# A change to a kernel

A Trainium2 kernel in Tile for eight cores. Each change is traced through the code before it is run; then its result is given, and at the end why.

## The inputs

From the reference program:

~~~python
D_MODEL = 1024
BATCH = 1
SEQ = 256
DEPTH = 2
CHUNK = 64
Q_BLOCK = 128
N_A_LAYERS = DEPTH // 2
N_B_LAYERS = DEPTH - N_A_LAYERS
DIFF_HEAD_DIM = 64
DIFF_V_DIM = 2 * DIFF_HEAD_DIM
DIFF_HEADS = D_MODEL // DIFF_V_DIM
DIFF_WIDTH = DIFF_HEADS * DIFF_V_DIM
MLA_NOPE_DIM = 128
MLA_ROPE_DIM = 64
MLA_V_DIM = 128
MLA_HEADS = D_MODEL // MLA_V_DIM
MLA_Q_RANK = 384
MLA_KV_RANK = 256
ROPE_BASE = 10000.0
N_EXPERTS = 32
N_GROUPS = 8
TOP_K = 2
EXPERT_FF = 256
NORM_EPS = 1e-5
DEEPNORM_ALPHA = (2 * DEPTH) ** 0.25
DEEPNORM_BETA = (8 * DEPTH) ** -0.25
kernel_name = 'hybrid_diffattn_mla_moe_deepnorm'
_drawn_inputs = setup_float32
def setup_float32(seed: int = 0) -> dict:
    key = jax.random.key(0)
    ks = jax.random.split(key, 19)
    d = D_MODEL
    def nrm(k, shape, scale):
        return jax.random.normal(k, shape, dtype=jnp.float32) * scale
    return {
        'x': nrm(ks[0], (BATCH, SEQ, d), 1.0),
        'diff_w_qkv': nrm(ks[1], (N_A_LAYERS, d, 3 * DIFF_WIDTH), d ** -0.5),
        'diff_lambda': nrm(ks[2], (N_A_LAYERS, 4, DIFF_HEAD_DIM), 0.1),
        'diff_subln_g': 1.0 + nrm(ks[3], (N_A_LAYERS, DIFF_V_DIM), 0.01),
        'diff_w_o': nrm(ks[4], (N_A_LAYERS, DIFF_WIDTH, d), DEEPNORM_BETA * DIFF_WIDTH ** -0.5),
        'mla_w_kv_a': nrm(ks[5], (d, MLA_KV_RANK + MLA_ROPE_DIM), d ** -0.5),
        'mla_kv_norm_g': 1.0 + nrm(ks[6], (MLA_KV_RANK,), 0.01),
        'mla_w_kv_b': nrm(ks[7], (MLA_KV_RANK, MLA_HEADS * (MLA_NOPE_DIM + MLA_V_DIM)), MLA_KV_RANK ** -0.5),
        'mla_w_q_a': nrm(ks[8], (N_B_LAYERS, d, MLA_Q_RANK), d ** -0.5),
        'mla_q_norm_g': 1.0 + nrm(ks[9], (N_B_LAYERS, MLA_Q_RANK), 0.01),
        'mla_w_q_b': nrm(ks[10], (N_B_LAYERS, MLA_Q_RANK, MLA_HEADS * (MLA_NOPE_DIM + MLA_ROPE_DIM)), MLA_Q_RANK ** -0.5),
        'mla_w_o': nrm(ks[11], (N_B_LAYERS, MLA_HEADS * MLA_V_DIM, d), DEEPNORM_BETA * (MLA_HEADS * MLA_V_DIM) ** -0.5),
        'router_w': nrm(ks[12], (d, N_EXPERTS), d ** -0.5),
        'router_b': nrm(ks[13], (N_EXPERTS,), 0.01),
        'moe_w_gate': nrm(ks[14], (DEPTH, N_EXPERTS, d, EXPERT_FF), d ** -0.5),
        'moe_w_up': nrm(ks[15], (DEPTH, N_EXPERTS, d, EXPERT_FF), d ** -0.5),
        'moe_w_down': nrm(ks[16], (DEPTH, N_EXPERTS, EXPERT_FF, d), DEEPNORM_BETA * EXPERT_FF ** -0.5),
        'ln_g': 1.0 + nrm(ks[17], (DEPTH, 2, d), 0.01),
        'ln_b': nrm(ks[18], (DEPTH, 2, d), 0.01),
    }
def setup_float32(seed=0):
    import zlib
    import numpy as np
    out = dict(_drawn_inputs(seed))
    spreads = {}
    factors = {'diff_subln_g': 8.0, 'mla_kv_norm_g': 8.0, 'mla_q_norm_g': 8.0}
    for name, (base, spread) in spreads.items():
        noise = np.random.default_rng([zlib.crc32(name.encode()), seed]).standard_normal(out[name].shape)
        drawn = base * np.exp(spread * noise) if base else spread * noise
        out[name] = jnp.asarray(drawn.astype(out[name].dtype))
    for name, factor in factors.items():
        out[name] = (out[name] * factor).astype(out[name].dtype)
    return out
def setup_inputs():
    return {k: jnp.asarray(v).astype(jnp.bfloat16) for k, v in setup_float32(0).items()}
~~~

## The kernel

This version passes the check below. Parts that the changes do not touch are left out, as marked.

~~~python
import math
import numpy as np
import ml_dtypes
import concourse.bass as bass
from concourse import mybir
F32 = mybir.dt.float32
BF = mybir.dt.bfloat16
F16 = mybir.dt.float16
U32 = mybir.dt.uint32
ACT = mybir.ActivationFunctionType
ALU = mybir.AluOpType
AX = mybir.AxisListType
EPS = 1e-5
ALPHA = 4.0 ** 0.25
LAM0 = 0.8 - 0.6 * math.exp(0.0)
QSCALE = 192.0 ** -0.5
GROUPS = [list(range(8))]
CAP = 64
# ... lines 19 to 45 left out
def kernel(tc, ins, outs):
# ... lines 47 to 50 left out
    ss = (p[:, None] % 64 == p[None, :] % 64).astype(np.float32)
    blk = (p[:, None] % 32 == p[None, :] % 32).astype(np.float32) / 1024
# ... lines 53 to 65 stand in the diff
        tc.sbuf_pool(name="work", bufs=1) as kp,
# ... lines 67 to 75 stand in the diff
            tc.add_manual_dep(a.ins, b.ins.name, mybir.DependencyInfo(kind, why))
        chain = []
        def pref(out, in_, gate=None, window=2):
            d = nc.sync.dma_start(out=out, in_=in_)
            if gate is not None:
                after(d, gate)
                if len(chain) >= window:
# ... lines 83 to 90 stand in the diff
            nc.sync.dma_start(out=xs[:, t], in_=xsrc[:, t])
        wqkv = [wp.tile([128, 8, 128], BF, name=f"wqkv{j}") for j in range(3)]
# ... lines 93 to 95 left out
        bias0 = wp.tile([128, 384], BF, name="bias0")
        nc.sync.dma_start(out=bias0[:], in_=biasd[bass.ds(pid_sp, 1)].rearrange("o p f -> p (o f)"))
        prow = wp.tile([96, 128], BF, name="prow")
# ... lines 99 to 101 left out
        lamt = wp.tile([128, 2, 2, 64], BF, name="lamt")
# ... lines 103 to 106 left out
        nc.sync.dma_start(out=prow[0:32, :], in_=ins["ln_g"].rearrange("l i (c p) -> (l i c) p", p=128))
        nc.sync.dma_start(out=prow[32:64, :], in_=ins["ln_b"].rearrange("l i (c p) -> (l i c) p", p=128))
# ... lines 109 to 114 stand in the diff
            nc.sync.dma_start(out=wo[:, 2 * i : 2 * i + 2], in_=wosrc[:, 2 * i : 2 * i + 2])
        rwb = wp.tile([128, 8, 32], BF, name="rwb")
# ... lines 117 to 120 left out
        for a, nm_ in enumerate(("ln_g", "ln_b")):
            src = ins[nm_].rearrange("l i (q f) -> q (l i) f", q=4)
            for q in range(4):
                nc.sync.dma_start(out=gbt[32 * q : 32 * q + 32, a], in_=src[q].partition_broadcast(32))
        def load_expert(l, e, gate=None):
            g = wp.tile([128, 8, 256], BF, name=f"wg{l}{e}", tag="wg", bufs=5)
            u = wp.tile([128, 8, 256], BF, name=f"wu{l}{e}", tag="wu", bufs=5)
            d = wp.tile([128, 2, 1024], BF, name=f"wd{l}{e}", tag="wd", bufs=5)
            pref(g[:], ins["moe_w_gate"][l, e].rearrange("(c p) f -> p c f", p=128), gate)
            pref(u[:], ins["moe_w_up"][l, e].rearrange("(c p) f -> p c f", p=128), gate)
            pref(d[:], ins["moe_w_down"][l, e].rearrange("(j p) d -> p j d", p=128), gate)
            return g, u, d
        moe0 = [load_expert(0, 0)]
        idf = c1[:, 0:128]
# ... lines 135 to 137 left out
        esh = wp.tile([128, 2, 32], F16, name="esh")
        nc.gpsimd.tensor_copy(out=esh[:].rearrange("p h t -> p (h t)"), in_=c1[:, 256:320])
        ones1 = wp.tile([128, 128], F32, name="ones1")
        nc.vector.memset(ones1[:], 1.0)
# ... lines 142 to 149 stand in the diff
        epst = eps3[:, 2:3]
# ... lines 151 to 162 stand in the diff
            for t in range(2):
                for cc in range(4):
                    c = half * 4 + cc
                    nc.tensor.transpose(pt[:, cc, t * 128 : (t + 1) * 128], xs[:, t, c * 128 : (c + 1) * 128], idb[:])
            if half == 0:
# ... lines 168 to 178 stand in the diff
            for c in range(8):
                nc.tensor.matmul(ps[:], wqkv[j][:, c, :], xT[:, c, :], start=(c == 0), stop=(c == 7))
        qT = ap.tile([128, 256], F32, name="qT")
        kT = ap.tile([128, 256], F32, name="kT")
        nc.scalar.mul(out=qT[:], in_=qps[:], mul=0.125)
        nc.vector.tensor_copy(out=kT[:], in_=kps[:])
        for t, (a, b) in enumerate(KR):
# ... lines 186 to 192 stand in the diff
            for c in range(8):
                nc.tensor.matmul(
# ... lines 195 to 210 stand in the diff
            return a.unsqueeze(2).to_broadcast([128, n, 32])
        def exchange(dst, src, **kw):
            with tc.collective(replica_groups=GROUPS, shared_outs=[dst], sems=1) as cc:
                (recv,) = cc.sems
                inc = cc.remote_dma_broadcast_einops(dst, src, remote_sem=recv, **kw)
                cc.wait_inc(recv, inc, acquire=[dst])
        def ln_stats(st):
            mv = psB((128, 3))
            nc.tensor.matmul(mv[:], blkf, st[:], start=True, stop=True)
            mvs = kp.tile([128, 3], F32, name="mvs")
            nc.vector.tensor_tensor(out=mvs[:], in0=mv[:], in1=eps3[:], op=ALU.add)
            var = kp.tile([128, 1], F32, name="var")
            nc.vector.scalar_tensor_tensor(
                out=var[:], in0=mvs[:, 0:1], scalar=mvs[:, 1:2], in1=mvs[:, 2:3], op0=ALU.mult, op1=ALU.add
            )
# ... lines 226 to 253 stand in the diff
                out=lg2[:], in0=lg1[:], scalar=rstd[0:32, 0:1], in1=brow[l][:], op0=ALU.mult, op1=ALU.add
            )
            zg = kp.tile([128, 256], F32, name="zg")
            nc.gpsimd.tensor_tensor(out=zg[:], in0=zn[:], in1=gbt[:, 0, 2 * l], op=ALU.mult)
            nc.gpsimd.tensor_tensor(out=x1h[:], in0=zg[:], in1=gbt[:, 1, 2 * l], op=ALU.add)
# ... lines 259 to 272 stand in the diff
                out=zn[:], in0=z[:], scalar1=mvs[:, 1:2], scalar2=rstd[:, 0:1], op0=ALU.add, op1=ALU.mult
            )
# ... lines 275 to 280 stand in the diff
            rs = kp.tile([32, 8, 8], F16, name="rs")
            th = kp.tile([32, 8, 4], F32, name="rth")
# ... lines 283 to 315 left out
            nc.vector.scalar_tensor_tensor(
# ... lines 317 to 322 left out
                accum_out=ssum[:],
# ... lines 324 to 331 left out
            with tc.collective(replica_groups=GROUPS, shared_outs=[xg[:], rr[:]], sems=2) as cc:
                sx, sr = cc.sems
                ix = cc.remote_dma_broadcast_einops(xg[:], x1h[:], remote_sem=sx, repeat="R (g t) f -> S (R t) g f", sizes={"g": 8})
# ... lines 335 to 342 stand in the diff
            off = kp.tile([128, 2], F32, name="off")
            nc.vector.tensor_scalar(out=off[:], in0=rr[:, :, 4], scalar1=-1024.0, scalar2=1024.0, op0=ALU.mult, op1=ALU.add)
            ps_ = kp.tile([128, 2], F32, name="ps_")
            nc.vector.tensor_tensor(out=ps_[:], in0=off[:], in1=pos[:, 0:2], op=ALU.add)
# ... lines 347 to 359 stand in the diff
                for half in range(2):
                    xp = psB((128, 4, CAP))
                    for cc_ in range(4):
                        c = half * 4 + cc_
                        for h in range(2):
# ... lines 365 to 371 stand in the diff
                    if half == 0:
                        nc.vector.tensor_copy(out=xc[:, 0:4], in_=xp[:])
# ... lines 374 to 376 left out
                for e in range(4):
                    for h in range(2):
# ... lines 379 to 394 stand in the diff
                    wg, wu, wd = weights[e]
                    gu = psB((128, 2, 2, CAP))
# ... lines 397 to 408 left out
                    sl = kp.tile([128, 2, CAP], F32, name="sl", bufs=2)
                    nc.vector.scalar_tensor_tensor(
# ... lines 411 to 474 stand in the diff
            )
            nc.vector.tensor_scalar(out=am[:, a:b], in0=P[:, 0, a:b], scalar1=sm[:, 2 * t : 2 * t + 1], scalar2=None, op0=ALU.mult)
            nc.vector.scalar_tensor_tensor(
                out=am[:, a:b], in0=P[:, 1, a:b], scalar=sm[:, 2 * t + 1 : 2 * t + 2], in1=am[:, a:b], op0=ALU.mult, op1=ALU.add
            )
            aTp = psB((128, 256))
# ... lines 481 to 493 stand in the diff
                nc.tensor.matmul(op_[:], aT[:, (t + k) * 128 : (t + k) * 128 + 128], v0[:, k, :], start=(k == 0), stop=(k == t))
# ... lines 495 to 516 stand in the diff
        )
        grw, grow, brow = [], [], []
        for l in range(2):
            gw = wp.tile([128, 8, 32], F32, name=f"grw{l}")
# ... lines 521 to 561 stand in the diff
        csh = wp.tile([128, 32], F32, name="csh")
# ... lines 563 to 579 stand in the diff
        ln_moe(x1, f0, 0, x2)
        wkr = wp.tile([128, 8, 128], BF, name="wkr")
# ... lines 582 to 588 left out
        x2T = psB((128, 256))
        for j in range(2):
            nc.tensor.transpose(x2T[:, j * 128 : (j + 1) * 128], x2[:, j * 128 : (j + 1) * 128], idf)
        x2T3 = x2T[:].rearrange("p (i t) -> p i t", i=8)
# ... lines 593 to 600 stand in the diff
        stat = [wqa[:, :, i * 128 : (i + 1) * 128] for i in range(3)]
# ... lines 602 to 618 left out
        krp = psB((128, 32))
# ... lines 620 to 622 left out
        lr = ap.tile([128, 64], F32, name="lr")
        ln = ap.tile([128, 5, 32], F32, name="ln")
        nc.gpsimd.tensor_tensor(out=ln[:], in0=lraw[:, 0:5], in1=bcc(par[:, 65:70], 5), op=ALU.mult)
        t_rt = nc.scalar.activation(out=lr[:], in_=lms[:], func=ACT.Sqrt, bias=epst)
        after(t_rt, pre, False)
# ... lines 628 to 652 stand in the diff
        for ch in range(2):
            for part in range(2):
# ... lines 655 to 661 stand in the diff
        for w in (wqb[:, :, 0:128], wqr[:]):
# ... lines 663 to 669 left out
        q1 = ap.tile([128, 256], F32, name="q1")
        nc.scalar.mul(out=q1[:], in_=qps1[0][:], mul=QSCALE)
        qr = ap.tile([128, 256], F32, name="qr")
        nc.vector.tensor_tensor(out=qr[:], in0=qps1[1][:], in1=csq, op=ALU.mult)
        ckc = ap.tile([128, 2, 8, 32], F16, name="ckc")
        for ch in range(2):
            nc.gpsimd.tensor_copy(out=ckc[:, ch], in_=lat_in(3 + ch, 0))
# ... lines 677 to 686 stand in the diff
                nc.tensor.matmul(
                    vp1[:, t, :], ckc[:, ch, 4 * t : 4 * t + 4].rearrange("p r t -> p (r t)"), wkvb[:, ch, 128:256], start=(ch == 0), stop=(ch == 1)
                )
        v1 = ap.tile([128, 2, 128], F16, name="v1")
        nm1 = ap.tile([128, 2], F32, name="nm1")
        sm1 = ap.tile([128, 2], F32, name="sm1")
        P1 = ap.tile([128, 384], F32, name="P1")
# ... lines 694 to 704 stand in the diff
            for k in range(a, b, 128):
# ... lines 706 to 737 stand in the diff
                out=out[0].rearrange("(r t) d -> t r d", r=8)[:, :, g * 256 : (g + 1) * 256],
                in_=og[32 * g : 32 * g + 32],
            )
~~~

## The check

Each version is built for the chip and then run in the instruction-level simulator with its race detector on. The run must end, and the outputs must be finite and agree with the reference within bounds. A version can fail by a data race, a semaphore race, a deadlock, NaN or inf, wrong values, a read of memory that it has not written, or a refusal by the build. The simulator fills memory that was never written with NaN and refuses most reads of bytes that still belong to an earlier tile. Tile gives a tile its slot at its first write; tiles of one tag take their slots in the order in which the code first writes them, while other ready work may be reordered; a deadlock over slots is found when the kernel is built.

## Change 1, to the kernel above

~~~diff
--- before.py
+++ after.py
@@ -53,13 +53,11 @@
     es = np.zeros((128, 2, 32), np.float32)
     for h in range(2):
         es[p, h, h * 16 + p % 16] = 1.0
-    idb_d = nc.inline_tensor(np.eye(128, dtype=np.float32).astype(ml_dtypes.bfloat16), name="idb_d")
     c1d = nc.inline_tensor(np.concatenate([np.eye(128, dtype=np.float32), blk, es.reshape(128, 64)], axis=1), name="c1d")
     c2d = nc.inline_tensor(np.concatenate([ss, cs * np.float32(QSCALE)], axis=1), name="c2d")
     biasd = nc.inline_tensor(_bias_table(), name="biasd")
     cshd = nc.inline_tensor(np.ascontiguousarray(cs.reshape(128, 8, 32).transpose(1, 0, 2)), name="cshd")
     pid_sp = nc.sync.partition_id()
-    pid_v = nc.vector.partition_id()
     with (
         tc.sbuf_pool(name="wts", bufs=1) as wp,
         tc.sbuf_pool(name="act", bufs=1) as ap,
@@ -67,9 +65,12 @@
         tc.psum_pool(name="ps", bufs=1) as pp,
     ):
         def psB(shape=(128, 512), dtype=F32):
-            return pp.tile(list(shape), dtype, name="psb", tag="B", bufs=4)
-        def psA():
-            return pp.tile([128, 4, 512], F32, name="psa", tag="A", bufs=1)
+            return pp.tile(list(shape), dtype, name="psb", tag="B", bufs=7)
+        def warm(src, n):
+            w = pp.tile([128, 512], F32, name="warm", tag="W", bufs=1)
+            f = src.shape[-1]
+            for _ in range(n):
+                nc.tensor.matmul(w[:, 0:f], onesh[:], src, start=True, stop=True, skip_group_check=True)
         def after(a, b, sync=True):
             kind = mybir.DependencyClass.Sync if sync else mybir.DependencyClass.NoSync
             why = mybir.DependencyReason.DATA if sync else mybir.DependencyReason.SCHED_ONLY
@@ -83,8 +84,14 @@
                     after(d, chain[-window])
             chain.append(d)
             return d
+        onesh = wp.tile([128, 128], F16, name="onesh")
+        nc.vector.memset(onesh[:], 1.0)
+        onesb = wp.tile([128, 128], BF, name="onesb")
+        nc.vector.memset(onesb[:], 1.0)
         idb = wp.tile([128, 128], BF, name="idb")
-        nc.scalar.dma_start(out=idb[:], in_=idb_d[:, :])
+        nc.gpsimd.affine_select(
+            out=idb[:], in_=onesb[:], pattern=[[1, 128]], compare_op=ALU.is_equal, fill=0.0, base=0, channel_multiplier=-1
+        )
         xs = ap.tile([128, 2, 1024], BF, name="xs")
         xsrc = ins["x"][0].rearrange("(t p) d -> p t d", p=128)
         for t in range(2):
@@ -109,6 +116,9 @@
         nc.sync.dma_start(out=prow[64:65, :], in_=ins["diff_subln_g"][:, :])
         nc.sync.dma_start(out=prow[65:68, :], in_=ins["mla_q_norm_g"][0].rearrange("(c p) -> c p", p=128))
         nc.sync.dma_start(out=prow[68:70, :], in_=ins["mla_kv_norm_g"].rearrange("(c p) -> c p", p=128))
+        xq = ap.tile([128, 256], BF, name="xq")
+        for q in range(4):
+            nc.sync.dma_start(out=xq[32 * q : 32 * q + 32, :], in_=ins["x"][0][bass.ds(pid_sp * 32, 32), q * 256 : q * 256 + 256])
         wo = wp.tile([128, 8, 1024], BF, name="wo0", tag="wo")
         wosrc = ins["diff_w_o"][0].rearrange("(h p) d -> p h d", p=128)
         for i in range(4):
@@ -142,8 +152,6 @@
         pm1 = wp.tile([128, 2], F32, name="pm1")
         nc.vector.memset(pm1[:, 0:1], 1.0)
         nc.vector.memset(pm1[:, 1:2], -1.0)
-        onesh = wp.tile([128, 128], F16, name="onesh")
-        nc.vector.memset(onesh[:], 1.0)
         eps3 = wp.tile([128, 3], F32, name="eps3")
         nc.vector.memset(eps3[:, 0:2], 0.0)
         nc.vector.memset(eps3[:, 2:3], EPS)
@@ -151,12 +159,13 @@
         mhalf = wp.tile([128, 1], F32, name="mhalf")
         nc.vector.memset(mhalf[:], -0.5)
         nc.scalar.preload_act_table_set("exp_and_others")
-        iota1 = wp.tile([128, CAP], F32, name="iota1")
-        nc.gpsimd.iota(iota1[:], [[1, CAP]], base=0, channel_multiplier=0, allow_small_or_imprecise_dtypes=True)
+        iota2 = wp.tile([128, 2 * CAP], F32, name="iota2")
+        nc.gpsimd.iota(iota2[:], [[0, 2], [1, CAP]], base=0, channel_multiplier=0, allow_small_or_imprecise_dtypes=True)
         tri = wp.tile([128, 128], F16, name="tri")
         nc.gpsimd.affine_select(
             out=tri[:], in_=onesh[:], pattern=[[1, 128]], compare_op=ALU.is_gt, fill=0.0, base=0, channel_multiplier=-1
         )
+        warm(onesh[:], 24)
         xT = ap.tile([128, 8, 256], BF, name="xT")
         for half in range(2):
             pt = psB((128, 4, 256), BF)
@@ -168,11 +177,11 @@
                 nc.vector.tensor_copy(out=xT[:, 0:4], in_=pt[:])
             else:
                 nc.scalar.copy(out=xT[:, 4:8], in_=pt[:])
-        S = psA()
+        S = [psB((128, 256)) for _ in range(4)]
         KR = [(0, 128), (128, 384)]
         for t, (a, b) in enumerate(KR):
             for cp in range(2):
-                nc.tensor.matmul(S[:, 2 * t + cp, 0 : b - a], idb[:], bias0[:, a:b], start=True, stop=False, skip_group_check=True)
+                nc.tensor.matmul(S[2 * t + cp][:, 0 : b - a], idb[:], bias0[:, a:b], start=True, stop=False, skip_group_check=True)
         qps = psB((128, 256))
         kps = psB((128, 256))
         for j, ps in ((0, qps), (1, kps)):
@@ -186,7 +195,7 @@
             for cp in range(2):
                 r = slice(cp * 64, cp * 64 + 64)
                 nc.tensor.matmul(
-                    S[:, 2 * t + cp, 0 : b - a], qT[r, t * 128 : (t + 1) * 128], kT[r, 0 : b - a], start=False, stop=True, skip_group_check=True
+                    S[2 * t + cp][:, 0 : b - a], qT[r, t * 128 : (t + 1) * 128], kT[r, 0 : b - a], start=False, stop=True, skip_group_check=True
                 )
         vp = psB((128, 2, 128))
         for t in range(2):
@@ -195,16 +204,6 @@
                     vp[:, t, :], xT[:, c, t * 128 : (t + 1) * 128], wqkv[2][:, c, :], start=(c == 0), stop=(c == 7)
                 )
         v0 = ap.tile([128, 2, 128], F32, name="v0")
-        lprod = ap.tile([128, 2, 64], F32, name="lprod")
-        nc.gpsimd.tensor_tensor(out=lprod[:], in0=lamt[:, :, 0, :], in1=lamt[:, :, 1, :], op=ALU.mult)
-        lsum = ap.tile([128, 2], F32, name="lsum")
-        nc.vector.tensor_reduce(out=lsum[:], in_=lprod[:], axis=AX.X, op=ALU.add)
-        lexp = ap.tile([128, 2], F32, name="lexp")
-        nc.scalar.activation(out=lexp[:], in_=lsum[:], func=ACT.Exp)
-        neglam = ap.tile([128, 1], F32, name="neglam")
-        nc.vector.tensor_scalar(
-            out=neglam[:], in0=lexp[:, 1:2], scalar1=lexp[:, 0:1], scalar2=-LAM0, op0=ALU.subtract, op1=ALU.add
-        )
         def bct(a, n=8):
             return a.unsqueeze(1).to_broadcast([128, n, 32])
         def bcc(a, n=8):
@@ -226,28 +225,34 @@
             rstd = kp.tile([128, 1], F32, name="rstd")
             nc.gpsimd.tensor_tensor(out=rstd[:], in0=var[:], in1=mhalf[:], op=ALU.pow)
             return mvs, rstd
-        def ln_attn(zT, l, x1, x1h):
-            zq = psB((128, 256))
+        def ln_z(x, ps, alpha_in1=None):
+            st = kp.tile([128, 3], F32, name="st")
+            z = kp.tile([128, 256], F32, name="z")
+            nc.vector.scalar_tensor_tensor(
+                out=z[:], in0=x[:], scalar=ALPHA, in1=ps[:], op0=ALU.mult, op1=ALU.add, accum_out=st[:, 0:1]
+            )
+            nc.gpsimd.tensor_scalar(out=st[:, 1:2], in0=st[:, 0:1], scalar1=-1.0, scalar2=None, op0=ALU.mult)
+            junk = kp.tile([128, 256], F32, name="junk")
+            nc.scalar.activation(out=junk[:], in_=z[:], func=ACT.Square, accum_out=st[:, 2:3])
+            return z, st
+        def ln_attn(x, ps, l, x1, x1h):
+            z, st = ln_z(x, ps)
+            zTp = psB((128, 8, 32))
             for j in range(2):
-                nc.tensor.transpose(zq[:, j * 128 : (j + 1) * 128], zT[:, 4 * j : 4 * j + 4, :].rearrange("p q t -> p (q t)"), idf)
-            sp = psB((128, 2))
-            for j in range(2):
-                nc.tensor.matmul(sp[:], zT[:, 4 * j : 4 * j + 4, :].rearrange("p q t -> p (q t)"), pm1[:], start=(j == 0), stop=(j == 1))
-            st = kp.tile([128, 3], F32, name="st")
-            nc.vector.tensor_copy(out=st[:, 0:2], in_=sp[:])
-            junk = kp.tile([128, 256], F32, name="junk")
-            nc.scalar.activation(out=junk[:], in_=zq[:], func=ACT.Square, accum_out=st[:, 2:3])
+                nc.tensor.transpose(zTp[:, 4 * j : 4 * j + 4, :].rearrange("p q t -> p (q t)"), z[:, j * 128 : (j + 1) * 128], idf)
+            zT = kp.tile([128, 8, 32], F32, name="zT")
+            nc.vector.tensor_copy(out=zT[:], in_=zTp[:])
+            mvs, rstd = ln_stats(st)
             L = psB((32, 32))
             for i in range(8):
                 nc.tensor.matmul(L[:], zT[:, i, :], grw[l][:, 2 * (i % 4) + i // 4, :], start=(i == 0), stop=(i == 7))
-            mvs, rstd = ln_stats(st)
+            zn = kp.tile([128, 256], F32, name="zn")
+            nc.vector.tensor_scalar(
+                out=zn[:], in0=z[:], scalar1=mvs[:, 1:2], scalar2=rstd[:, 0:1], op0=ALU.add, op1=ALU.mult
+            )
             lg1 = kp.tile([32, 32], F32, name="lg1")
             nc.vector.scalar_tensor_tensor(
                 out=lg1[:], in0=grow[l][:], scalar=mvs[0:32, 1:2], in1=L[:], op0=ALU.mult, op1=ALU.add
-            )
-            zn = kp.tile([128, 256], F32, name="zn")
-            nc.vector.tensor_scalar(
-                out=zn[:], in0=zq[:], scalar1=mvs[:, 1:2], scalar2=rstd[:, 0:1], op0=ALU.add, op1=ALU.mult
             )
             lg2 = kp.tile([32, 32], F32, name="lg2")
             nc.vector.scalar_tensor_tensor(
@@ -259,14 +264,7 @@
             nc.gpsimd.tensor_tensor(out=x1[:], in0=zg[:], in1=gbt[:, 1, 2 * l], op=ALU.add)
             return lg2
         def ln_moe(x1, f, l, dst):
-            st = kp.tile([128, 3], F32, name="st2")
-            z = kp.tile([128, 256], F32, name="z")
-            nc.vector.scalar_tensor_tensor(
-                out=z[:], in0=x1[:], scalar=ALPHA, in1=f[:], op0=ALU.mult, op1=ALU.add, accum_out=st[:, 0:1]
-            )
-            nc.gpsimd.tensor_scalar(out=st[:, 1:2], in0=st[:, 0:1], scalar1=-1.0, scalar2=None, op0=ALU.mult)
-            junk = kp.tile([128, 256], F32, name="junk")
-            nc.scalar.activation(out=junk[:], in_=z[:], func=ACT.Square, accum_out=st[:, 2:3])
+            z, st = ln_z(x1, f)
             mvs, rstd = ln_stats(st)
             zn = kp.tile([128, 256], F32, name="zn")
             nc.vector.tensor_scalar(
@@ -275,6 +273,16 @@
             zg = kp.tile([128, 256], F32, name="zg")
             nc.vector.tensor_tensor(out=zg[:], in0=zn[:], in1=gbt[:, 0, 2 * l + 1], op=ALU.mult)
             nc.vector.tensor_tensor(out=dst[:], in0=zg[:], in1=gbt[:, 1, 2 * l + 1], op=ALU.add)
+        def out_proj(zq, w, lhs):
+            first = None
+            for n, (h, o) in enumerate(lhs):
+                for q in range(4):
+                    m = nc.tensor.matmul(
+                        zq[32 * q : 32 * q + 32, :], o, w[:, h, q * 256 : q * 256 + 256],
+                        start=(n == 0), stop=(n == len(lhs) - 1), skip_group_check=True,
+                    )
+                    first = first or m
+            return first
         def moe(l, lgt, x1h, weights, on_arrival=None):
             xg = kp.tile([128, 8, 256], F16, name="xg")
             rr = kp.tile([128, 2, 8], F16, name="rr")
@@ -335,8 +343,9 @@
                 ir = cc.remote_dma_broadcast_einops(rr[:], rs[:], remote_sem=sr, rearrange="R (h t) S f -> S (R t) h f", sizes={"h": 2})
                 cc.wait_inc(sr, ir, acquire=[rr[:]])
                 cc.wait_inc(sx, ix, acquire=[xg[:]])
+            warm(x1h[:], 14)
             pos = psB((128, 4))
-            nc.tensor.matmul(pos[:, 0:2], tri[:], rr[:, :, 4], start=True, stop=False, skip_group_check=True)
+            g_rr = nc.tensor.matmul(pos[:, 0:2], tri[:], rr[:, :, 4], start=True, stop=False, skip_group_check=True)
             nc.tensor.matmul(pos[:, 1:2], onesh[:], rr[:, 0, 4:5], start=False, stop=True, skip_group_check=True)
             nc.tensor.matmul(pos[:, 2:3], onesh[:], rr[:, 0, 4:5], start=True, stop=False, skip_group_check=True)
             nc.tensor.matmul(pos[:, 2:3], onesh[:], rr[:, 1, 4:5], start=False, stop=True, skip_group_check=True)
@@ -347,13 +356,11 @@
             cnt = kp.tile([1, 1], mybir.dt.int32, name="cnt")
             fs = kp.tile([128, 2, 2, 512], F16, name="fs")
             def one_pass(k):
-                pk_ = ps_
                 if k:
-                    pk_ = kp.tile([128, 2], F32, name="pk_")
-                    nc.vector.tensor_scalar(out=pk_[:], in0=ps_[:], scalar1=float(-CAP * k), scalar2=None, op0=ALU.add)
-                pm = kp.tile([128, 2, CAP], F16, name="pm")
+                    nc.vector.tensor_scalar(out=ps_[:], in0=ps_[:], scalar1=float(-CAP), scalar2=None, op0=ALU.add)
+                pm = kp.tile([128, 2, 2 * CAP], F16, name="pm")
                 for h in range(2):
-                    nc.vector.tensor_scalar(out=pm[:, h], in0=iota1[:], scalar1=pk_[:, h : h + 1], scalar2=None, op0=ALU.is_equal)
+                    nc.vector.tensor_scalar(out=pm[:, h], in0=iota2[:], scalar1=ps_[:, h : h + 1], scalar2=None, op0=ALU.is_equal)
                 if k == 0:
                     nc.vector.tensor_copy(out=cnt[:], in_=pos[0:1, 2:3])
                 xc = kp.tile([128, 8, CAP], F16, name="xc")
@@ -365,7 +372,7 @@
                             nc.tensor.matmul(
                                 xp[:, cc_, :],
                                 xg[:, (c // 2) * 2 + h, (c % 2) * 128 : (c % 2) * 128 + 128],
-                                pm[:, h],
+                                pm[:, h, 0:CAP],
                                 start=(h == 0),
                                 stop=(h == 1),
                             )
@@ -379,16 +386,16 @@
                         nc.tensor.matmul(
                             wb[:, e, :],
                             rr[:, h, e : e + 1].to_broadcast([128, 128]),
-                            pm[:, h],
+                            pm[:, h, 0:CAP],
                             start=(h == 0),
                             stop=(h == 1),
                         )
                 wbs = kp.tile([128, 4, CAP], F32, name="wbs")
                 nc.scalar.copy(out=wbs[:], in_=wb[:])
-                pmt = psB((CAP, 2, 128), F16)
+                pmt = psB((128, 2, 128), F16)
                 for h in range(2):
                     nc.tensor.transpose(pmt[:, h], pm[:, h], idh[:])
-                pt = kp.tile([CAP, 2, 128], F16, name="pt")
+                pt = kp.tile([128, 2, 128], F16, name="pt")
                 nc.scalar.copy(out=pt[:], in_=pmt[:])
                 hs = kp.tile([128, 4, 2, CAP], F16, name="hs")
                 for e in range(4):
@@ -411,64 +418,82 @@
                         out=sl[:], in0=tt[:], scalar=1.0, in1=gu[:, 0], op0=ALU.add, op1=ALU.mult
                     )
                     nc.vector.tensor_tensor(out=hs[:, e], in0=sl[:], in1=uw[:], op=ALU.mult)
-                ys = kp.tile([CAP, 2, 512], F16, name="ys")
-                for n in range(2):
-                    yp = psB((CAP, 512))
+                ys = kp.tile([128, 512], F16, name="ys")
+                for a in range(2):
+                    yp = psB((128, 256))
                     for e in range(4):
                         for j in range(2):
+                            for n in range(2):
+                                nc.tensor.matmul(
+                                    yp[n * CAP : (n + 1) * CAP, :],
+                                    hs[:, e, j],
+                                    weights[e][2][:, j, n * 512 + a * 256 : n * 512 + a * 256 + 256],
+                                    start=(e == 0 and j == 0),
+                                    stop=(e == 3 and j == 1),
+                                )
+                    if a == 0:
+                        nc.vector.tensor_copy(out=ys[:, 0:256], in_=yp[:])
+                    else:
+                        nc.scalar.copy(out=ys[:, 256:512], in_=yp[:])
+                for a in range(2):
+                    fp = [psB((128, 2, 256)) for _ in range(2)]
+                    for h in range(2):
+                        for n in range(2):
                             nc.tensor.matmul(
-                                yp[:],
-                                hs[:, e, j],
-                                weights[e][2][:, j, n * 512 : (n + 1) * 512],
-                                start=(e == 0 and j == 0),
-                                stop=(e == 3 and j == 1),
+                                fp[n][:, h],
+                                pt[n * CAP : (n + 1) * CAP, h, :],
+                                ys[n * CAP : (n + 1) * CAP, a * 256 : a * 256 + 256],
+                                start=True,
+                                stop=True,
                             )
-                    if n == 0:
-                        nc.vector.tensor_copy(out=ys[:, n], in_=yp[:])
-                    else:
-                        nc.scalar.copy(out=ys[:, n], in_=yp[:])
-                fp = psA()
-                for n in range(2):
-                    for h in range(2):
-                        o = fp[:, n * 2 + h, :]
-                        nc.tensor.matmul(o, pt[:, h], ys[:, n], start=True, stop=True)
+                    for n in range(2):
+                        dst = fs[:, :, n, a * 256 : a * 256 + 256]
                         if k:
-                            nc.vector.tensor_tensor(out=fs[:, h, n], in0=fs[:, h, n], in1=o, op=ALU.add)
-                        elif h == 0:
-                            nc.vector.tensor_copy(out=fs[:, h, n], in_=o)
+                            nc.vector.tensor_tensor(out=dst, in0=dst, in1=fp[n][:], op=ALU.add)
+                        elif n == 0:
+                            nc.vector.tensor_copy(out=dst, in_=fp[n][:])
                         else:
-                            nc.scalar.copy(out=fs[:, h, n], in_=o)
-                return fs
+                            nc.scalar.copy(out=dst, in_=fp[n][:])
             one_pass(0)
             nreg = nc.values_load(cnt[0:1, 0:1], min_val=0, max_val=256)
             with tc.If(nreg > CAP):
-                for k in range(1, 256 // CAP):
-                    one_pass(k)
+                with tc.For_i(1, 256 // CAP, 1):
+                    one_pass(1)
             fr = kp.tile([128, 2, 1024], F16, name="fr")
             exchange(fr[:], fs[:].rearrange("p h n f -> p h (n f)"), rearrange="R (S t) h f -> S (R t) h f")
             fsum = psB((128, 256))
             first = None
-            for q in range(4):
-                for h in range(2):
+            for h in range(2):
+                for q in range(4):
                     m = nc.tensor.matmul(
-                        fsum[32 * q : 32 * q + 32, :], esh[:, h], fr[:, h, q * 256 : q * 256 + 256], start=(h == 0), stop=(h == 1)
+                        fsum[32 * q : 32 * q + 32, :], esh[:, h], fr[:, h, q * 256 : q * 256 + 256], start=(h == 0), stop=(h == 1), skip_group_check=True
                     )
                     first = first or m
-            return fsum, first
+            return fsum, first, g_rr
         nm = ap.tile([128, 4], F32, name="nm")
         sm = ap.tile([128, 4], F32, name="sm")
         P = ap.tile([128, 2, 384], F32, name="P")
         am = ap.tile([128, 384], F32, name="am")
         aT = ap.tile([128, 384], F32, name="aT")
         for t, (a, b) in enumerate(KR):
-            nc.vector.tensor_reduce(
-                out=nm[:, 2 * t : 2 * t + 2], in_=S[:, 2 * t : 2 * t + 2, 0 : b - a], axis=AX.X, op=ALU.max, negate=True
-            )
             for cp in range(2):
                 i = 2 * t + cp
+                nc.vector.tensor_reduce(out=nm[:, i : i + 1], in_=S[i][:, 0 : b - a], axis=AX.X, op=ALU.max, negate=True)
                 nc.scalar.activation(
-                    out=P[:, cp, a:b], in_=S[:, i, 0 : b - a], func=ACT.Exp, bias=nm[:, i : i + 1], accum_out=sm[:, i : i + 1]
+                    out=P[:, cp, a:b], in_=S[i][:, 0 : b - a], func=ACT.Exp, bias=nm[:, i : i + 1], accum_out=sm[:, i : i + 1]
                 )
+        lprod = ap.tile([128, 2, 64], F32, name="lprod")
+        nc.gpsimd.tensor_tensor(out=lprod[:], in0=lamt[:, :, 0, :], in1=lamt[:, :, 1, :], op=ALU.mult)
+        lsum = ap.tile([128, 2], F32, name="lsum")
+        nc.vector.tensor_reduce(out=lsum[:], in_=lprod[:], axis=AX.X, op=ALU.add)
+        lexp = ap.tile([128, 2], F32, name="lexp")
+        nc.scalar.activation(out=lexp[:], in_=lsum[:], func=ACT.Exp)
+        neglam = ap.tile([128, 1], F32, name="neglam")
+        nc.vector.tensor_scalar(
+            out=neglam[:], in0=lexp[:, 1:2], scalar1=lexp[:, 0:1], scalar2=-LAM0, op0=ALU.subtract, op1=ALU.add
+        )
+        nc.vector.tensor_copy(out=v0[:], in_=vp[:])
+        for t, (a, b) in enumerate(KR):
             nc.vector.reciprocal(out=sm[:, 2 * t : 2 * t + 2], in_=sm[:, 2 * t : 2 * t + 2])
             nc.vector.tensor_scalar(
                 out=sm[:, 2 * t + 1 : 2 * t + 2], in0=sm[:, 2 * t + 1 : 2 * t + 2], scalar1=neglam[:, 0:1], scalar2=None, op0=ALU.mult
@@ -481,13 +506,18 @@
             for k in range(a, b, 128):
                 nc.tensor.transpose(aTp[:, k - a : k - a + 128], am[:, k : k + 128], idf)
             nc.scalar.copy(out=aT[:, a:b], in_=aTp[:, 0 : b - a])
-            if t == 0:
-                nc.scalar.copy(out=v0[:], in_=vp[:])
+        par = wp.tile([128, 96], F32, name="par")
+        ppar = psB((128, 96), BF)
+        nc.tensor.transpose(ppar[:], prow[:], idb[0:96, 0:96])
+        nc.vector.tensor_copy(out=par[:], in_=ppar[:])
+        subg = wp.tile([128, 1], F32, name="subg")
+        nc.vector.tensor_scalar(out=subg[:], in0=par[:, 64:65], scalar1=1.0 - LAM0, scalar2=None, op0=ALU.mult)
         oss = ap.tile([128, 2], F32, name="oss")
         orstd = ap.tile([128, 2], F32, name="orstd")
         on = ap.tile([128, 2, 128], F32, name="on")
         ojunk = ap.tile([128, 128], F32, name="ojunk")
         oT = psB((128, 256))
+        ops = []
         for t in range(2):
             op_ = psB((128, 128))
             for k in range(t + 1):
@@ -495,22 +525,7 @@
             nc.scalar.activation(out=ojunk[:], in_=op_[:], func=ACT.Square, scale=128.0 ** -0.5, accum_out=oss[:, t : t + 1])
             nc.gpsimd.tensor_scalar(out=oss[:, t : t + 1], in0=oss[:, t : t + 1], scalar1=EPS, scalar2=None, op0=ALU.add)
             nc.gpsimd.tensor_tensor(out=orstd[:, t : t + 1], in0=oss[:, t : t + 1], in1=mhalf[:], op=ALU.pow)
-            nc.vector.tensor_scalar(out=on[:, t], in0=op_[:], scalar1=orstd[:, t : t + 1], scalar2=None, op0=ALU.mult)
-            nc.tensor.transpose(oT[:, t * 128 : (t + 1) * 128], on[:, t], idf)
-        par = wp.tile([128, 96], F32, name="par")
-        ppar = psB((128, 96), BF)
-        nc.tensor.transpose(ppar[:], prow[:], idb[0:96, 0:96])
-        nc.vector.tensor_copy(out=par[:], in_=ppar[:])
-        subg = wp.tile([128, 1], F32, name="subg")
-        nc.vector.tensor_scalar(out=subg[:], in0=par[:, 64:65], scalar1=1.0 - LAM0, scalar2=None, op0=ALU.mult)
-        osend = ap.tile([128, 8, 2, 32], F16, name="osend")
-        oT3 = oT[:].rearrange("p (s t) -> p s t", s=8)
-        nc.vector.tensor_scalar(out=osend[:, :, 0, :], in0=oT3, scalar1=subg[:, 0:1], scalar2=None, op0=ALU.mult)
-        nc.vector.scalar_tensor_tensor(
-            out=osend[:, :, 1, :], in0=oT3, scalar=subg[:, 0:1], in1=osend[:, :, 0, :], op0=ALU.mult, op1=ALU.subtract
-        )
-        orecv = ap.tile([128, 8, 64], F16, name="orecv")
-        exchange(orecv[:], osend[:].rearrange("p s h t -> p s (h t)"), rearrange="R p S f -> S p R f")
+            ops.append(op_)
         rbh = wp.tile([32, 8, 4], F32, name="rbh")
         nc.gpsimd.tensor_scalar(
             out=rbh[:].rearrange("p g e -> p (g e)"), in0=rb[:], scalar1=0.5, scalar2=None, op0=ALU.add
@@ -521,41 +536,36 @@
             nc.gpsimd.tensor_tensor(out=gw[:], in0=rwb[:], in1=bcc(par[:, l * 16 : l * 16 + 8]), op=ALU.mult)
             bw = kp.tile([128, 8, 32], F32, name="brw")
             nc.gpsimd.tensor_tensor(out=bw[:], in0=rwb[:], in1=bcc(par[:, 32 + l * 16 : 32 + l * 16 + 8]), op=ALU.mult)
-            rows = psB((32, 2, 32))
+            gbs = kp.tile([128, 2, 32], F32, name="gbs")
             for a, w in enumerate((gw, bw)):
-                for c in range(8):
-                    nc.tensor.matmul(rows[:, a, :], ones1[:, 0:32], w[:, c, :], start=(c == 0), stop=(c == 7))
+                nc.vector.tensor_reduce(out=gbs[:, a], in_=w[:].rearrange("p c e -> p e c"), axis=AX.X, op=ALU.add)
+            rows = psB((32, 64))
+            nc.tensor.matmul(rows[:], ones1[:, 0:32], gbs[:].rearrange("p a e -> p (a e)"), start=True, stop=True)
             rw_s = wp.tile([32, 2, 32], F32, name=f"rows{l}")
-            nc.vector.tensor_copy(out=rw_s[:], in_=rows[:])
+            nc.vector.tensor_copy(out=rw_s[:].rearrange("p a e -> p (a e)"), in_=rows[:])
             grw.append(gw)
             grow.append(rw_s[:, 0])
             brow.append(rw_s[:, 1])
-        xaz = ap.tile([128, 2, 4, 2, 32], F32, name="xaz")
-        nc.gpsimd.memset(xaz[:, :, :, 1, :], 0.0)
-        for j in range(2):
-            nc.vector.tensor_scalar(
-                out=xaz[:, j, :, 0, :], in0=xT[:, j::2, bass.ds(pid_v * 32, 32)], scalar1=ALPHA, scalar2=None, op0=ALU.mult
-            )
-        hps = psB((128, 8, 64))
-        nc.tensor.matmul(
-            hps[:].rearrange("p i t -> p (i t)"), idf, xaz[:].rearrange("p j q h t -> p (j q h t)"), start=True, stop=False, skip_group_check=True
+        for t in range(2):
+            nc.vector.tensor_scalar(out=on[:, t], in0=ops[t][:], scalar1=orstd[:, t : t + 1], scalar2=None, op0=ALU.mult)
+            nc.tensor.transpose(oT[:, t * 128 : (t + 1) * 128], on[:, t], idf)
+        osend = ap.tile([128, 8, 2, 32], F16, name="osend")
+        oT3 = oT[:].rearrange("p (s t) -> p s t", s=8)
+        nc.vector.tensor_scalar(out=osend[:, :, 0, :], in0=oT3, scalar1=subg[:, 0:1], scalar2=None, op0=ALU.mult)
+        nc.vector.scalar_tensor_tensor(
+            out=osend[:, :, 1, :], in0=oT3, scalar=subg[:, 0:1], in1=osend[:, :, 0, :], op0=ALU.mult, op1=ALU.subtract
         )
-        first = None
-        for i in range(8):
-            c = 2 * (i % 4) + i // 4
-            for h in range(8):
-                m = nc.tensor.matmul(
-                    hps[:, i, :], wo[:, h, c * 128 : (c + 1) * 128], orecv[:, h, :], start=False, stop=(h == 7), skip_group_check=True
-                )
-                first = first or m
+        orecv = ap.tile([128, 8, 64], F16, name="orecv")
+        exchange(orecv[:], osend[:].rearrange("p s h t -> p s (h t)"), rearrange="R p S f -> S p R f")
+        warm(osend[:].rearrange("p s h t -> p (s h t)"), 4)
+        hps = psB((128, 256))
+        first = out_proj(hps, wo, [(h, orecv[:, h, i * 32 : i * 32 + 32]) for h in range(8) for i in range(2)])
         for e in range(1, 4):
             moe0.append(load_expert(0, e, gate=first))
-        z0 = ap.tile([128, 8, 32], F32, name="z0")
-        nc.vector.tensor_reduce(out=z0[:], in_=hps[:].rearrange("p i (h t) -> p i t h", h=2), axis=AX.X, op=ALU.add)
         x1 = ap.tile([128, 256], F32, name="x1")
         x1h = ap.tile([128, 256], F16, name="x1h")
-        lg0 = ln_attn(z0, 0, x1, x1h)
-        f0, g2 = moe(0, lg0, x1h, moe0)
+        lg0 = ln_attn(xq, hps, 0, x1, x1h)
+        f0, g2, grr = moe(0, lg0, x1h, moe0)
         c2 = wp.tile([128, 384], F32, name="c2")
         wqa = wp.tile([128, 8, 384], BF, name="wqa")
         wkva = wp.tile([128, 8, 320], BF, name="wkva")
@@ -563,17 +573,18 @@
         bias1 = wp.tile([128, 384], BF, name="bias1")
         wqb = wp.tile([128, 3, 192], BF, name="wqb")
         wkvb = wp.tile([128, 2, 256], BF, name="wkvb")
-        pref(wqa[:], ins["mla_w_q_a"][0].rearrange("(c p) f -> p c f", p=128))
-        pref(wkva[:], ins["mla_w_kv_a"].rearrange("(c p) f -> p c f", p=128))
-        nc.sync.dma_start(out=csh[:], in_=cshd[bass.ds(pid_sp, 1)].rearrange("o p f -> p (o f)"))
-        pref(c2[:], c2d[:, :])
-        pref(bias1[:], biasd[8])
-        pref(wqb[:], ins["mla_w_q_b"][0].rearrange("(c p) f -> p c f", p=128))
-        pref(wkvb[:], ins["mla_w_kv_b"].rearrange("(c p) f -> p c f", p=128))
+        pref(wqa[:], ins["mla_w_q_a"][0].rearrange("(c p) f -> p c f", p=128), gate=grr)
+        pref(wkva[:], ins["mla_w_kv_a"].rearrange("(c p) f -> p c f", p=128), gate=grr)
+        pref(csh[:], cshd[bass.ds(pid_sp, 1)].rearrange("o p f -> p (o f)"), gate=grr)
+        pref(c2[:], c2d[:, :], gate=grr)
+        pref(bias1[:], biasd[8], gate=grr)
+        pref(wqb[:], ins["mla_w_q_b"][0].rearrange("(c p) f -> p c f", p=128), gate=grr)
+        pref(wkvb[:], ins["mla_w_kv_b"].rearrange("(c p) f -> p c f", p=128), gate=grr)
         wo1 = wp.tile([128, 8, 1024], BF, name="wo1", tag="wo")
         wosrc1 = ins["mla_w_o"][0].rearrange("(h p) d -> p h d", p=128)
         for i in range(4):
             pref(wo1[:, 2 * i : 2 * i + 2], wosrc1[:, 2 * i : 2 * i + 2], gate=g2)
+        moe1 = [load_expert(1, 0, gate=g2)]
         ssf = c2[:, 0:128]
         csq = c2[:, 128:384]
         x2 = ap.tile([128, 256], F32, name="x2")
@@ -593,8 +604,6 @@
         x2s = ap.tile([128, 8, 2, 32], F16, name="x2s")
         t_sq = nc.scalar.copy(out=x2s[:, :, 0, :], in_=x2T3)
         nc.vector.tensor_tensor(out=x2s[:, :, 1, :], in0=x2T3, in1=x2s[:, :, 0, :], op=ALU.subtract)
-        xa2 = ap.tile([128, 256], F32, name="xa2")
-        t_sq = nc.scalar.mul(out=xa2[:], in_=x2T[:], mul=ALPHA)
         pre = nc.scalar.preload_act_table_set("sqrt_and_others")
         after(pre, t_sq, False)
         lat = psB((128, 6, 64))
@@ -628,25 +637,39 @@
         pre2 = nc.scalar.preload_act_table_set("exp_and_others")
         after(pre2, t_rt, False)
         nc.vector.reciprocal(out=lr[:], in_=lr[:])
+        lk = ap.tile([128, 192], F16, name="lk")
+        lq = ap.tile([128, 192], F16, name="lq")
+        lk4 = lk[:, 0:128].rearrange("p (c h t) -> p c h t", c=2, h=2)
+        lq4 = lq[:].rearrange("p (c h t) -> p c h t", c=3, h=2)
+        nc.scalar.copy(out=lk[:].bitcast(F32)[:, 64:96], in_=krp[:])
+        nc.vector.tensor_tensor(out=ln[:, 3:5], in0=ln[:, 3:5], in1=bct(lr[:, 32:64], 2), op=ALU.mult)
         nc.vector.tensor_tensor(out=ln[:, 0:3], in0=ln[:, 0:3], in1=bct(lr[:, 0:32], 3), op=ALU.mult)
-        nc.vector.tensor_tensor(out=ln[:, 3:5], in0=ln[:, 3:5], in1=bct(lr[:, 32:64], 2), op=ALU.mult)
-        ls = ap.tile([128, 384], F16, name="ls")
-        ls5 = ls[:, 0:320].rearrange("p (c h t) -> p c h t", c=5, h=2)
-        nc.vector.tensor_copy(out=ls[:].bitcast(F32)[:, 160:192], in_=krp[:])
-        nc.vector.tensor_copy(out=ls5[:, :, 0, :], in_=ln[:])
-        nc.vector.tensor_tensor(out=ls5[:, :, 1, :], in0=ln[:], in1=ls5[:, :, 0, :], op=ALU.subtract)
-        S1 = psA()
-        for t, (a, b) in enumerate(KR):
-            nc.tensor.matmul(S1[:, t, 0 : b - a], idb[:], bias1[:, a:b], start=True, stop=False, skip_group_check=True)
-        lg = ap.tile([128, 8, 384], F16, name="lg")
-        exchange(
-            lg[:].rearrange("p r f -> p (r f)").bitcast(U32).rearrange("p (r f) -> p r f", r=8), ls[:].bitcast(U32), repeat="R p f -> S p R f"
-        )
+        nc.vector.tensor_copy(out=lk4[:, :, 0, :], in_=ln[:, 3:5])
+        nc.scalar.copy(out=lq4[:, :, 0, :], in_=ln[:, 0:3])
+        nc.vector.tensor_tensor(out=lk4[:, :, 1, :], in0=ln[:, 3:5], in1=lk4[:, :, 0, :], op=ALU.subtract)
+        nc.vector.tensor_tensor(out=lq4[:, :, 1, :], in0=ln[:, 0:3], in1=lq4[:, :, 0, :], op=ALU.subtract)
+        S1 = [psB((128, 256)) for _ in range(2)]
+        for t, (a, b) in enumerate(KR):
+            nc.tensor.matmul(S1[t][:, 0 : b - a], idb[:], bias1[:, a:b], start=True, stop=False, skip_group_check=True)
+        warm(lk[:], 16)
+        gk = ap.tile([128, 8, 192], F16, name="gk")
+        gq = ap.tile([128, 8, 192], F16, name="gq")
+        def u32(t):
+            return t[:].rearrange("p r f -> p (r f)").bitcast(U32).rearrange("p (r f) -> p r f", r=8)
+        with tc.collective(replica_groups=GROUPS, shared_outs=[u32(gk), u32(gq)], sems=2) as cc:
+            s0, s1 = cc.sems
+            i0 = cc.remote_dma_broadcast_einops(u32(gk), lk[:].bitcast(U32), remote_sem=s0, repeat="R p f -> S p R f")
+            i1 = cc.remote_dma_broadcast_einops(u32(gq), lq[:].bitcast(U32), remote_sem=s1, repeat="R p f -> S p R f")
+            cc.wait_inc(s0, i0, acquire=[u32(gk)])
+            cc.wait_inc(s1, i1, acquire=[u32(gq)])
         krD = ap.tile([128, 8, 32], F32, name="krD")
-        nc.gpsimd.tensor_copy(out=krD[:], in_=lg[:].rearrange("p r f -> p (r f)").bitcast(F32).rearrange("p (r f) -> p r f", r=8)[:, :, 160:192])
+        nc.gpsimd.tensor_copy(out=krD[:], in_=gk[:].rearrange("p r f -> p (r f)").bitcast(F32).rearrange("p (r f) -> p r f", r=8)[:, :, 64:96])
         def lat_in(ch, part):
+            if ch >= 3:
+                o = (ch - 3) * 64 + part * 32
+                return gk[:, :, o : o + 32]
             o = ch * 64 + part * 32
-            return lg[:, :, o : o + 32]
+            return gq[:, :, o : o + 32]
         kp1 = psB((128, 256))
         n = 0
         g3 = None
@@ -655,7 +678,7 @@
                 m = nc.tensor.matmul(kp1[:], wkvb[:, ch, 0:128], lat_in(3 + ch, part), start=(n == 0), stop=(n == 3))
                 g3 = g3 or m
                 n += 1
-        moe1 = [load_expert(1, e, gate=g3) for e in range(4)]
+        moe1 += [load_expert(1, e, gate=g3) for e in range(1, 4)]
         k1 = ap.tile([128, 256], F32, name="k1")
         nc.vector.tensor_copy(out=k1[:], in_=kp1[:])
         qps1 = []
@@ -677,10 +700,10 @@
         krf = krD[:].rearrange("p r t -> p (r t)")
         for t, (a, b) in enumerate(KR):
             q = slice(t * 128, (t + 1) * 128)
-            nc.tensor.matmul(S1[:, t, 0 : b - a], q1[:, q], k1[:, 0 : b - a], start=False, stop=False, skip_group_check=True)
+            nc.tensor.matmul(S1[t][:, 0 : b - a], q1[:, q], k1[:, 0 : b - a], start=False, stop=False, skip_group_check=True)
         for t, (a, b) in enumerate(KR):
             q = slice(t * 128, (t + 1) * 128)
-            nc.tensor.matmul(S1[:, t, 0 : b - a], qr[:, q], krf[:, 0 : b - a], start=False, stop=True, skip_group_check=True)
+            nc.tensor.matmul(S1[t][:, 0 : b - a], qr[:, q], krf[:, 0 : b - a], start=False, stop=True, skip_group_check=True)
         vp1 = psB((128, 2, 128))
         for t in range(2):
             for ch in range(2):
@@ -694,11 +717,12 @@
         p1 = ap.tile([128, 384], F16, name="p1")
         pT = ap.tile([128, 384], F16, name="pT")
         for t, (a, b) in enumerate(KR):
-            nc.vector.tensor_reduce(out=nm1[:, t : t + 1], in_=S1[:, t, 0 : b - a], axis=AX.X, op=ALU.max, negate=True)
+            nc.vector.tensor_reduce(out=nm1[:, t : t + 1], in_=S1[t][:, 0 : b - a], axis=AX.X, op=ALU.max, negate=True)
             e_ = nc.scalar.activation(
-                out=P1[:, a:b], in_=S1[:, t, 0 : b - a], func=ACT.Exp, bias=nm1[:, t : t + 1], accum_out=sm1[:, t : t + 1]
+                out=P1[:, a:b], in_=S1[t][:, 0 : b - a], func=ACT.Exp, bias=nm1[:, t : t + 1], accum_out=sm1[:, t : t + 1]
             )
             after(e_, pre2, False)
+        for t, (a, b) in enumerate(KR):
             nc.vector.reciprocal(out=sm1[:, t : t + 1], in_=sm1[:, t : t + 1])
             nc.vector.tensor_scalar(out=p1[:, a:b], in0=P1[:, a:b], scalar1=sm1[:, t : t + 1], scalar2=None, op0=ALU.mult)
             pTp = psB((128, 256), F16)
@@ -706,32 +730,30 @@
                 nc.tensor.transpose(pTp[:, k - a : k - a + 128], p1[:, k : k + 128], idh[:])
             nc.scalar.copy(out=pT[:, a:b], in_=pTp[:, 0 : b - a])
             if t == 0:
-                nc.scalar.copy(out=v1[:], in_=vp1[:])
+                nc.vector.tensor_copy(out=v1[:], in_=vp1[:])
         oT1 = psB((128, 256))
         nc.tensor.matmul(oT1[:], v1[:, 0, :], pT[:, 0:256], start=True, stop=False, skip_group_check=True)
         nc.tensor.matmul(oT1[:, 128:256], v1[:, 1, :], pT[:, 256:384], start=False, stop=True, skip_group_check=True)
         os1 = ap.tile([128, 8, 32], F16, name="os1")
         nc.vector.tensor_copy(out=os1[:].rearrange("p s t -> p (s t)"), in_=oT1[:])
-        hp1 = psB((128, 8, 32))
-        nc.tensor.matmul(hp1[:].rearrange("p i t -> p (i t)"), idf, xa2[:], start=True, stop=False, skip_group_check=True)
         or1 = ap.tile([128, 8, 32], F16, name="or1")
         exchange(or1[:], os1[:], rearrange="R p S f -> S p R f")
-        for i in range(8):
-            c = 2 * (i % 4) + i // 4
-            for h in range(8):
-                nc.tensor.matmul(
-                    hp1[:, i, :], wo1[:, h, c * 128 : (c + 1) * 128], or1[:, h, :], start=False, stop=(h == 7), skip_group_check=True
-                )
-        z2 = ap.tile([128, 8, 32], F32, name="z2")
-        nc.vector.tensor_copy(out=z2[:], in_=hp1[:])
+        hp1 = psB((128, 256))
+        out_proj(hp1, wo1, [(h, or1[:, h, :]) for h in range(8)])
         x3 = ap.tile([128, 256], F32, name="x3")
         x3h = ap.tile([128, 256], F16, name="x3h")
-        lg1_ = ln_attn(z2, 1, x3, x3h)
-        f1, _ = moe(1, lg1_, x3h, moe1)
+        lg1_ = ln_attn(x2, hp1, 1, x3, x3h)
+        f1, _, _ = moe(1, lg1_, x3h, moe1)
         x4 = ap.tile([128, 256], BF, name="x4")
         ln_moe(x3, f1, 1, x4)
         og = ap.tile([128, 8, 256], BF, name="og")
-        exchange(og[:], x4[:], repeat="R p f -> S p R f")
+        with tc.collective(replica_groups=GROUPS, shared_outs=[og[0:64], og[64:128]], sems=2) as cc:
+            incs = []
+            for i in range(2):
+                r = slice(i * 64, i * 64 + 64)
+                incs.append(cc.remote_dma_broadcast_einops(og[r], x4[r, :], remote_sem=cc.sems[i], repeat="R p f -> S p R f"))
+            for i in range(2):
+                cc.wait_inc(cc.sems[i], incs[i], acquire=[og[i * 64 : i * 64 + 64]])
         for g in range(4):
             eng = nc.sync if g % 2 == 0 else nc.scalar
             eng.dma_start(
~~~

### Trace

1. Hunks in order.
- Setup: `idb_d` and `pid_v` go. Tag B goes from 4 to 7 bufs, tag A goes, and tag W (1 buf) comes with `warm`.
- `onesh` moves up, and `idb` comes from `affine_select` over `onesb`. `xq` is new, from `x`. `iota2` is [128,128].
- `S` becomes four B tiles.
- `lprod`..`neglam` move later. `ln_z` and `ln_attn` now work row-wise, and `out_proj` is new.
- `moe`: a `warm`, doubled `pm`, `ys` [128,512], `fp` as pairs of B tiles, `ps_` decremented in place in a `For_i`, and `fsum` reordered.
- Layer 0: `par`/`subg` move, `rows` is formed through `gbs`, and `hps` is [128,256].
- Prefetch: gate `grr`, and expert (1,0) early.
- Layer 1: `ls` splits into `lk` and `lq`, `lg` into `gk` and `gq`, with two semaphores. `S1` is two B tiles, `warm(lk[:], 16)` is added, and `xa2` goes.
- Output: `og` moves in two 64-partition halves.

2. PSUM space. 7 B banks plus 1 W bank make 8 banks. The largest B tiles are `psB((128, 4, 256), BF)` = 4·256·2 = 2048 bytes and `psB((128, 2, 256))` = 2·256·4 = 2048 bytes. Each fits one bank.

3. Do the slots lock up at the start? First writes go `pt0, pt1, S0..S3, qps` (slots 1-7). `kps` then needs `pt0`, freed by the copy into `xT[:, 0:4]`. `vp` needs `pt1`, freed by the scalar copy. `aTp` takes `qps` or `kps`, already read into `qT`/`kT`. Then come `ppar`, op0, op1, rows0, rows1 and `oT`. The live set is at most op0, op1, one `rows` and `oT`. Closed.

4. Slots in layer 1. `S1` (2), `kp1`, `qps1` (2) and `vp1` make 6 at most, and the first `pTp` is the seventh. `kp1` is freed by the `k1` copy. In `moe`, `pos` plus `xp`, `wb`, `pmt`, `gu`, `yp` and two `fp` could reach 7 or more together, but `xp`, `wb` and `pmt` are each copied out before the later ones need a slot. No cycle.

5. `idb`: the value is x − p, kept where equal to 0, fill 0. This gives the identity in BF. `onesb` is written by memset first. `iota2` has pattern [[0,2],[1,64]]: 0..63 twice. `pm[:, h]` is thus the old mask twice, and its [128,128] transpose puts rows 0-63 and a copy in 64-127.

6. `yp`: n=0 writes partitions 0-63 and n=1 writes 64-127. The Trainium skill's PSUM page says the zero region is the bank times the quadrants written, so the second `start` does not clear the first group. `ys` row n·64+slot, column a·256+f holds output n·512+a·256+f. Closed.

7. Are the row tiles of `fp` safe? `pt[n * CAP : (n + 1) * CAP...]` starts at partition 0 or 64, so n=0 and n=1 are different row tiles, which here may not share a bank without a wait or an explicit drain between them. `fp[n][:, h]` keeps n=0 in one tile and n=1 in the other. h=0 and h=1 share a bank on one row tile. The second `start` clears bits only, and the h=0 data stays. Closed by `fp = [psB((128, 2, 256)) for _ in range(2)]`.

8. The loop: trips 1, 2 and 3 each subtract 64 from `ps_`, giving −64, −128, −192 as `-CAP * k` did. `if k:` is true with k=1, and `fs` is accumulated. `cnt` is copied only at k=0. All 256 positions are covered.

9. `out_proj`: lhs is [128,32], rhs `w[:, h, q*256...]`, and output quadrant q. For layer 0 n runs 0..15 (8 heads by high and low part), start at 0, stop at 15, and each quadrant has its own group. `xq[32q+t]` is token pid·32+t, features q·256.., the same layout as `gbt`. `z` = ALPHA·x + ps has one PSUM input.

10. `ln_attn` logits: the transpose of `z[:, j*128...]` lands at i = 4j+q, feature q·256+j·128+p, so c = 2q+j = `2 * (i % 4) + i // 4`. Match. `st` holds sum, −sum and sum of squares, as `ln_stats` needs. The GpSimd operand `st` is SBUF.

11. `gbs` sums `w` over c, then a ones matmul sums over partitions: the same total as eight matmuls. The `fsum` reorder sets `start` at h=0 for each quadrant, and quadrants are independent.

12. Prefetch: tag wg has 5 bufs. moe0 takes four, and `load_expert(1, 0, gate=g2)` the fifth. The next three wait for moe0 readers, which precede them. `grr` is a matmul already issued before these loads in code. Closed.

13. `lk`: columns 0:128 are written by `lk4` in F16. Columns 128:192 are written by `nc.scalar.copy(out=lk[:].bitcast(F32)[:, 64:96], in_=krp[:])`. F32 elements 64..95 are F16 elements 128..191, so all bytes are written. `gk` is read back at F32 64:96 for `krD`, and `lat_in(3+ch, part)` takes offset ch·64+part·32. The exchange itself is bitcast to U32. Correct.

14. What does `warm(lk[:], 16)` read? `src` is `lk` as F16, f = 192, so `nc.tensor.matmul(w[:, 0:f], onesh[:], src, ...)` streams columns 128..191 as F16 although they hold halves of F32 numbers. Are those halves finite as F16? For a value near 1 the upper half begins with F32 exponent 127, whose top five bits are 01111: finite. The lower half is 16 mantissa bits. Where they are spread, the five bits read as an exponent are all ones once in 32.

15. There are 32 lower-half columns of 128 partitions, 4096 halves, so about 128 are inf or NaN. A column avoids them with chance (31/32)^128, about 2 %. Could the low mantissa bits be zero? `krp` is an F32 PSUM matmul result. Its producing lines are left out, but it is kept in 32-bit form rather than rounded to F16, which fits a full mantissa. So almost every even column among 128..191 of `w` comes out inf or NaN, on every core, in each of 16 matmuls.

16. Does this reach an output? `w` is never read, so the network values do not change. But the operand and the PSUM result are non-finite on the way. The other warm sources (`onesh`, `x1h`, `osend`) are true F16 values. The old `ls` had the same mixed contents, yet it was touched only through U32 or F32 views, or in its pure F16 columns. `warm(lk[:], 16)` is the first F16 read of those bits.

17. Collective halves: `og[0:64]` and `og[64:128]` each have their own semaphore and are both waited on before the output DMAs. `gk` and `gq` likewise have s0 and s1. No shared count.

18. Weighing: space, slots, banks and layouts close. The one fault found is in step 14, present on every schedule since data alone decides it. It harms no output, so it counts only where non-finite values on the way are caught. The forecast is non-finite values in the `warm` tile in layer 1. What stays open is whether an unread result is judged.

Verdict before the run: it produces NaN or inf (chance of passing: 36 in 100).

### Result

The version produced NaN or inf.

~~~text
concourse.bass_interp.WorkerFailure: Worker process crashed during simulation: 1 (exit code 1), 2 (exit code 1), 3 (exit code 1), 4 (exit code 1), 5 (exit code 1), 6 (exit code 1), 7 (exit code 1), 8 (exit code 1)
Worker 1 raised bass_rust.NonfiniteError: lk_1259 has 114 nan elements, 0.4638671875%
(The other workers' errors are in this exception's `raised`, and on stderr.)
~~~

## Trying a fix

Steps 14 and 15 found it: `warm(lk[:], 16)`. Worker 1's message names the operand, `lk_1259`, with 114 NaN; 114 of 128·192 = 24576 elements is 0.4638671875 %. A repair can keep this read inside `lk[:, 0:128]`; the other `warm` sources hold true values.

~~~diff
--- before.py
+++ after.py
@@ -652,5 +652,5 @@
         for t, (a, b) in enumerate(KR):
             nc.tensor.matmul(S1[t][:, 0 : b - a], idb[:], bias1[:, a:b], start=True, stop=False, skip_group_check=True)
-        warm(lk[:], 16)
+        warm(lk[:, 0:128], 16)
         gk = ap.tile([128, 8, 192], F16, name="gk")
         gq = ap.tile([128, 8, 192], F16, name="gq")
~~~

Columns 0:128 hold only the F16 high and low parts written through `lk4`, so operand and sums stay finite. `warm` takes f = 128 from the slice; the count of 16 and the PSUM bank are unchanged. The bitcast bytes are then read only through U32 or F32 views. The main risk is a second fault hidden behind the stop, in the split collectives, layer 1 or the output halves. Layer 0 computations that feed `lk` already ran. Chance of passing: 83 in 100.

The patched version passed the check.

The run confirms that limiting the source to `lk[:, 0:128]` ends the refusal, and no second fault stood behind it; the patched version was not run on a chip. The patch cures the fault: the non-finite bits are no longer streamed. It gives up 64 columns in each of the 16 matmuls, and their wait for the `krp` copy. The other `warm` sources need no mending. The slice `lk[:, 0:128]` is one repair and not the only one: another source whose bits are finite as read, such as `onesh`, would also keep NaN out of the operand.

## Why change 1 failed

The deciding rule, as the message and the repair together show it: a matmul operand that holds a NaN in the dtype in which the matmul reads it is refused, even where the product is unused. In the kernel before the change, `ls` was safe because no F16 read touched its F32 part.

On a chip only the checker objects: `w` is never read, every `warm` matmul has `start=True`, which overwrites, and `gk` carries the same bits either way.

The trace in hindsight. Steps 13 to 16 reached the true cause; step 14 decided it. Step 18 misplaces the event: it forecasts "non-finite values in the `warm` tile", but the check stopped at the operand. The result settles two doubts: an unread product does not excuse a non-finite operand, and `krp` does carry spread low mantissa bits, which step 15 had inferred while its producing lines were left out. The trace named no second fault. The patched version differs from the failing one only in the `warm` line, so its pass agrees with the closures on slots, banks and semaphores.

To carry over. When a dummy or warm-up matmul is added, check that its operand slice is finite in the dtype in which the matmul reads it. Bytes written through a `bitcast` view of another dtype can form NaN or inf in that dtype, and such a read can be refused even if the product is unused. The same can hold for other instructions that read such bytes as floating-point numbers.
